# A change to a kernel

A Trainium2 kernel in Tile for eight cores. Each change is traced through the code before it is run; then its result is given, and at the end why.

## The inputs

From the reference program:

~~~python
D_MODEL = 1024
BATCH = 1
SEQ = 1024
DEPTH = 2
N_HEADS = D_MODEL // 128
QK_NOPE_DIM = 64
QK_ROPE_DIM = 32
QK_HEAD_DIM = QK_NOPE_DIM + QK_ROPE_DIM
V_HEAD_DIM = 64
ATTN_WIDTH = N_HEADS * V_HEAD_DIM
Q_LORA_RANK = D_MODEL // 4
KV_LORA_RANK = D_MODEL // 4
ROPE_THETA = 10000.0
Q_BLOCK = 128
FOURIER_WIDTH = D_MODEL // 2
FOURIER_GROUP_DIM = 128
N_FOURIER_GROUPS = FOURIER_WIDTH // FOURIER_GROUP_DIM
N_BRANCHES = 2
NORM_EPS = 1e-6
IN_WIDTH = (Q_LORA_RANK + KV_LORA_RANK + QK_ROPE_DIM + ATTN_WIDTH
            + 2 * FOURIER_WIDTH + N_BRANCHES * D_MODEL)
kernel_name = "hybrid_mla_fourier_gated_encoder"
_drawn_inputs = setup_float32
def setup_float32(seed: int = 0) -> dict:
    key = jax.random.key(0)
    ks = jax.random.split(key, 14)
    L, D = DEPTH, D_MODEL
    def nrm(k, shape, fan_in):
        return jax.random.normal(k, shape, jnp.float32) * fan_in ** -0.5
    def gain(k, shape):
        return 1.0 + 0.05 * jax.random.normal(k, shape, jnp.float32)
    return {
        "x": jax.random.normal(ks[0], (BATCH, SEQ, D), jnp.float32),
        "norm_g": gain(ks[1], (L, D)),
        "w_in": nrm(ks[2], (L, D, IN_WIDTH), D),
        "q_latent_g": gain(ks[3], (L, Q_LORA_RANK)),
        "kv_latent_g": gain(ks[4], (L, KV_LORA_RANK)),
        "w_uq": nrm(ks[5], (L, Q_LORA_RANK, N_HEADS * QK_HEAD_DIM), Q_LORA_RANK),
        "w_ukv": nrm(ks[6], (L, KV_LORA_RANK, N_HEADS * (QK_NOPE_DIM + V_HEAD_DIM)), KV_LORA_RANK),
        "q_head_g": gain(ks[7], (L, QK_HEAD_DIM)),
        "k_head_g": gain(ks[8], (L, QK_HEAD_DIM)),
        "w_attn_proj": nrm(ks[9], (L, ATTN_WIDTH, D), ATTN_WIDTH),
        "w_fourier_proj": nrm(ks[10], (L, FOURIER_WIDTH, D), FOURIER_WIDTH),
        "b_merge": 0.1 * jax.random.normal(ks[11], (L, N_BRANCHES, D), jnp.float32),
        "w_out": nrm(ks[12], (L, D, D), D) * (2 * DEPTH) ** -0.5,
    }
def setup_float32(seed=0):
    import zlib
    import numpy as np
    out = dict(_drawn_inputs(seed))
    spreads = {}
    factors = {'norm_g': 4.523,
     'q_latent_g': 8.0,
     'kv_latent_g': 8.0,
     'w_uq': 3.629,
     'w_ukv': 3.277,
     'q_head_g': 8.0,
     'k_head_g': 8.0,
     'w_attn_proj': 3.274,
     'b_merge': 8.0}
    for name, (base, spread) in spreads.items():
        noise = np.random.default_rng([zlib.crc32(name.encode()), seed]).standard_normal(out[name].shape)
        drawn = base * np.exp(spread * noise) if base else spread * noise
        out[name] = __import__('jax').numpy.asarray(drawn.astype(out[name].dtype))
    for name, factor in factors.items():
        out[name] = (out[name] * factor).astype(out[name].dtype)
    return out
def setup_inputs():
    return {k: jnp.asarray(v).astype(jnp.bfloat16) for k, v in setup_float32(0).items()}
~~~

## The kernel

This version passes the check below. Parts that the changes do not touch are left out, as marked.

~~~python
from collections import deque
import numpy as np
from concourse import mybir
import concourse.bass as bass
BF = mybir.dt.bfloat16
F32 = mybir.dt.float32
F16 = mybir.dt.float16
FR = mybir.dt.float32r
AF = mybir.ActivationFunctionType
OP = mybir.AluOpType
AX = mybir.AxisListType
GROUPS = [list(range(8))]
EPS = 1e-6
QK_SCALE = 96.0 ** -0.5
def input_shard_spec():
    return {}
def _tables():
    n = np.arange(128)
    t1 = np.zeros((128, 8, 16, 2))
    for r in range(8):
        k2 = r + 8 * np.arange(16)
        a = 2 * np.pi * np.outer(n, k2) / 128
# ... lines 23 to 48 left out
def kernel(tc, ins, outs):
# ... lines 50 to 55 left out
    ACT, DVE, POOL, PE = nc.scalar, nc.vector, nc.gpsimd, nc.tensor
# ... lines 57 to 63 left out
    ):
        def psW(name, shape=(128, 512), dt=F32):
            return pp.tile(list(shape), dt, name=name, tag="W", bufs=2)
        def psS(name, shape=(128, 512), dt=F32):
            return pp.tile(list(shape), dt, name=name, tag="S", bufs=2)
        def psT(name, shape=(128, 512), dt=F32):
            return pp.tile(list(shape), dt, name=name, tag="T", bufs=2)
        def psO(name, shape=(128, 512), dt=F32):
            return pp.tile(list(shape), dt, name=name, tag="O", bufs=1)
        def psM(name, shape=(128, 512), dt=F32):
            return pp.tile(list(shape), dt, name=name, tag="M", bufs=1)
        ACT.preload_act_table_set("natural_log_exp_and_others")
        xrow = cst.tile([128, 1024], BF, name="xrow")
# ... lines 77 to 80 left out
        e32 = cst.tile([128, 128], F32, name="e32")
        ACT.dma_start(out=e32[:], in_=e32_d[:, :])
        vec = cst.tile([48, 128], BF, name="vec")
        ACT.dma_start(out=vec[0:16, :], in_=ins["norm_g"].rearrange("l (k p) -> (l k) p", p=128))
        ACT.dma_start(out=vec[16:48, :], in_=ins["b_merge"].rearrange("l b (k p) -> (l b k) p", p=128))
        vec2 = cst.tile([4, 96], BF, name="vec2")
        ACT.dma_start(out=vec2[0:2, :], in_=ins["q_head_g"][:, :])
        ACT.dma_start(out=vec2[2:4, :], in_=ins["k_head_g"][:, :])
        vec3 = cst.tile([4, 256], BF, name="vec3")
        ACT.dma_start(out=vec3[0:2, :], in_=ins["q_latent_g"][:, :])
        ACT.dma_start(out=vec3[2:4, :], in_=ins["kv_latent_g"][:, :])
        W = [{}, {}]
        gated = {}
        def gate(key, inst):
            info = mybir.DependencyInfo(mybir.DependencyClass.Sync, mybir.DependencyReason.DATA)
            for d in gated.pop(key, []):
                tc.add_manual_dep(d.ins, inst.ins.name, info, reason="weights after the exchange")
        def load_lat(l):
            w = W[l]["lat"] = wp.tile([128, 8, 544], BF, name="w_lat")
            src = ins["w_in"][l].rearrange("(k p) c -> p k c", p=128)
            for i in range(8):
                nc.sync.dma_start(out=w[:, i, :], in_=src[:, i, 0:544])
        def load_up(l):
            w = W[l]["ukv"] = wp.tile([128, 2, 1024], BF, name="w_ukv")
            src = ins["w_ukv"][l].rearrange("(k p) c -> p k c", p=128)
            for i in range(2):
                nc.sync.dma_start(out=w[:, i, :], in_=src[:, i, :])
            w = W[l]["uq"] = wp.tile([128, 2, 768], BF, name="w_uq")
            src = ins["w_uq"][l].rearrange("(k p) c -> p k c", p=128)
            for i in range(2):
                nc.sync.dma_start(out=w[:, i, :], in_=src[:, i, :])
        items = [(l, nm) for l in range(2) for nm in ("u", "zf", "za", "g0", "g1", "g2", "g3", "fp", "ap", "o0", "o1")]
        ring = {"next": 0, "free": 8}
        COL0 = {"u": 1056, "zf": 1568, "za": 544, "g0": 3104, "g1": 3616, "g2": 2080, "g3": 2592, "o0": 0, "o1": 512}
        HELD = {(0, "g1"): 0, (0, "g2"): 0, (0, "g3"): 0, (0, "fp"): 0, (1, "ap"): 1, (1, "o0"): 1, (1, "o1"): 1}
        def load_ring(l, nm):
            held = gated.setdefault(HELD[(l, nm)], []) if (l, nm) in HELD else []
            if nm in ("fp", "ap"):
                w = wgp.tile([128, 4, 1024], BF, name="w_" + nm, tag="g")
# ... lines 120 to 123 left out
            else:
                w = wgp.tile([128, 8, 512], BF, name="w_" + nm, tag="g")
# ... lines 126 to 129 left out
            W[l][nm] = w
        def refill(done=0):
            ring["free"] += done
            while ring["next"] < len(items) and ring["free"] > 0:
                if items[ring["next"]] == (1, "u"):
                    load_lat(1)
                    load_up(1)
                load_ring(*items[ring["next"]])
                ring["next"] += 1
                ring["free"] -= 1
        load_lat(0)
        load_up(0)
        ctw = cst.tile([128, 192], F32, name="ctw")
# ... lines 143 to 145 left out
        t16 = cst.tile([128, 768], F16, name="t16")
# ... lines 147 to 151 left out
        idb = cst.tile([128, 128], BF, name="idb")
        DVE.tensor_copy(idb[:], e32[:])
        idr = cst.tile([128, 128], FR, name="idr")
        DVE.tensor_copy(idr[:], e32[:])
        id2r = cst.tile([128, 128], FR, name="id2r")
        DVE.tensor_scalar_mul(id2r[:], e32[:], 2.0)
        negi = cst.tile([128, 128], BF, name="negi")
        DVE.tensor_scalar_mul(negi[:], e32[:], -1.0)
        onesb = cst.tile([128, 2], BF, name="onesb")
        DVE.memset(onesb[:], 1.0)
        ones16 = cst.tile([128, 128], F16, name="ones16")
        POOL.memset(ones16[:], 1.0)
        epst = cst.tile([128, 1], F32, name="epst")
        POOL.memset(epst[:], EPS)
        nmp = cst.tile([128, 8, 128], BF, name="nmp")
        POOL.memset(nmp[:], 0.0)
        va = cst.tile([128, 8, 66], F16, name="va")
        POOL.memset(va[:, :, 64:66], 2.0)
        idh = cst.tile([128, 128], F16, name="idh")
        DVE.tensor_copy(idh[:], e32[:])
        recvK = cst.tile([128, 8, 128], FR, name="recvK")
        recvQ = [cst.tile([128, 8, 64], FR, name="recvQ%d" % h) for h in range(2)]
        recvO = [cst.tile([64, 8, 64], F16, name="recvO%d" % h) for h in range(2)]
        recvFV = cst.tile([128, 8, 16, 12], F16, name="recvFV")
        DVE.tensor_copy(recvK[96:97, :, :], ones16[96:97, :].unsqueeze(1).broadcast_to([1, 8, 128]))
        warm = cst.tile([128, 512], BF, name="warm")
# ... lines 178 to 183 left out
        vT = cst.tile([128, 48], F32, name="vT")
        DVE.tensor_copy(vT[:], vT_ps[:, 0:48])
        hb = cst.tile([128, 32], F32, name="hb")
        DVE.tensor_scalar_mul(hb[:], vT[:, 16:48], 0.5)
        xT = sb.tile([128, 8, 128], F32, name="xT", bufs=2)
# ... lines 189 to 193 left out
        def keep_warm():
            PE.matmul(psT("wm_ps")[:, :], warm[:, 0:128], warm[:], start=True, stop=True)
        filler = deque()
        posts = deque()
        def fill(n=1):
            for _ in range(n):
                late = list(posts)
                posts.clear()
                if filler:
                    filler.popleft()()
                for f in late:
                    f()
        tabs = []
        gl = cst.tile([128, 2, 512], BF, name="gl")
        gh = cst.tile([128, 4, 32], BF, name="gh")
        def latent_gain(l, eng):
            g_ps = psW("gl_ps")
            for i in range(2):
                PE.matmul(g_ps[:, 256 * i:256 * i + 256], idb[0:4, 2 * i + l:2 * i + l + 1].broadcast_to([4, 128]), vec3[:, :], start=True, stop=True)
            eng(gl[:, l, :], g_ps[:, :])
        def head_tables():
            h_ps = psT("h_ps", (128, 1024), BF)
            PE.transpose(h_ps[0:96, 0:4], vec2[:, :], idb[0:4, 0:4])
            hg = cst.tile([96, 4], F32, name="hg")
            DVE.tensor_copy(hg[:], h_ps[0:96, 0:4])
            gqk = cst.tile([96, 2], F32, name="gqk")
# ... lines 220 to 225 left out
            for l in range(2):
                tq = cst.tile([128, 64], F32, name="tq_%d" % l)
                tk = cst.tile([128, 64], F32, name="tk_%d" % l)
# ... lines 229 to 232 left out
        with tc.manual_schedule(engines={mybir.EngineType.PE, mybir.EngineType.Activation, mybir.EngineType.DVE}):
            for l in range(2):
                w = W[l]
                gT = vT[:, 8 * l:8 * l + 8]
                hi = sb.tile([128, 8, 128], BF, name="hi")
                lo = sb.tile([128, 8, 128], BF, name="lo")
                sq = sb.tile([128, 8, 128], BF, name="sq")
                lat = psO("lat")
                kp = psM("kp")
                st = sb.tile([128, 16], F32, name="st", bufs=2)
                dg = sb.tile([128, 128], F16, name="dg")
                def row_stats():
                    ms = psW("ms")
                    for k in range(8):
                        PE.matmul(ms[:, 0:2], sq[:, k, :], onesb[:], start=k == 0, stop=k == 7)
                    ACT.activation(st[:, 0:1], ms[:, 0:1], AF.Ln, scale=1.0 / 1024, bias=epst[:])
                    ACT.activation(st[:, 1:2], st[:, 0:1], AF.Exp, scale=-0.5)
                    DVE.tensor_scalar(st[:, 2:3], ms[:, 0:1], EPS / 1024, EPS * EPS, op0=OP.mult, op1=OP.add)
                    DVE.tensor_scalar_mul(dg[:], e32[:], st[:, 1:2])
                def lat_mm(k):
                    for part, src in enumerate((hi, lo)):
                        st, sp = part == 0 and k == 0, part == 1 and k == 7
                        PE.matmul(lat[:, :], src[:, k, :], w["lat"][:, k, 0:512], start=st, stop=sp)
                        PE.matmul(kp[:, 0:32], src[:, k, :], w["lat"][:, k, 512:544], start=st, stop=sp)
                def scale_x(k, src):
                    ACT.activation(hi[:, k, :], src, AF.Copy, scale=gT[:, k:k + 1])
                    DVE.scalar_tensor_tensor(lo[:, k, :], src, gT[:, k:k + 1], hi[:, k, :], op0=OP.mult, op1=OP.subtract)
# ... lines 260 to 272 left out
                else:
                    xn = sb.tile([128, 8, 128], F32, name="xT", bufs=2)
                    for k in range(8 + 2):
                        if k < 8:
                            if k % 4 == 0:
                                x_ps2 = psS("x_ps2")
                            c = k % 4
                            for i in range(8):
                                PE.matmul(x_ps2[:, 128 * c:128 * c + 128], W[0]["o%d" % (k // 4)][:, i, 128 * c:128 * c + 128], mT[:, i, :], start=i == 0, stop=i == 7)
                            if c == 3:
                                refill(1)
                            DVE.scalar_tensor_tensor(xn[:, k, :], x_ps2[:, 128 * c:128 * c + 128], 0.5, xT[:, k, :], op0=OP.mult, op1=OP.add)
                            scale_x(k, xn[:, k, :])
                            POOL.tensor_tensor(sq[:, k, :], xn[:, k, :], xn[:, k, :], op=OP.mult)
                            if k == 7:
                                ACT.preload_act_table_set("natural_log_exp_and_others")
                        if k >= 2:
                            if k == 9:
                                row_stats()
                            lat_mm(k - 2)
                    xT = xn
                gqk, tq, tk = tabs[l]
                xg = sb.tile([128, 4, 128], F32, name="xg")
# ... lines 296 to 300 left out
                rb = sb.tile([128, 128], F32, name="rb")
                ACT.copy(rb[:], rb_ps[:, 0:128])
                cg = sb.tile([128, 512], F32, name="cg")
                chi = sb.tile([128, 512], BF, name="chi")
                clo = sb.tile([128, 512], BF, name="clo")
                scr = sb.tile([128, 768], F32, name="scr")
                KV, QL = slice(256, 512), slice(0, 256)
# ... lines 308 to 312 left out
                hn = sb.tile([128, 8, 128], F16, name="hn")
# ... lines 314 to 316 left out
                cT = sb.tile([128, 8, 128], BF, name="cT")
# ... lines 318 to 325 left out
                kpe = sb.tile([128, 32], F32, name="kpe")
# ... lines 327 to 330 left out
                sqp = sb.tile([128, 32], F32, name="sqp")
# ... lines 332 to 334 left out
                for i in range(4):
                    PE.matmul(k_ps[:, :], cT[:, i, :], ukv[:, i % 2, :, 0:64], start=i == 0, stop=i == 3)
                q_ps = [psS("q_ps0"), psS("q_ps1")]
                for b in range(2):
                    for i in range(4):
                        PE.matmul(q_ps[b][:, 0:384], cT[:, 4 + i, :], w["uq"][:, i % 2, 384 * b:384 * b + 384], start=i == 0, stop=i == 3)
                v_ps = psT("v_ps")
                for i in range(4):
                    PE.matmul(v_ps[:, :], cT[:, i, :], ukv[:, i % 2, :, 64:128], start=i == 0, stop=i == 3)
                for k in range(4):
                    DVE.scalar_tensor_tensor(hn[:, k, :], xT[:, k, :], gT[:, k:k + 1], rb[:], op0=OP.mult, op1=OP.mult)
                POOL.tensor_scalar(st[:, 9:10], st[:, 4:5], 1.0 / 256, st[:, 2:3], op0=OP.mult, op1=OP.add)
                POOL.tensor_scalar_mul(st[:, 9:10], st[:, 9:10], EPS)
                kA = sb.tile([128, 32], F32, name="kA")
                kB = sb.tile([128, 32], F32, name="kB")
                POOL.tensor_tensor(kA[:], kpe[:], tk[:, 0:32], op=OP.mult)
                POOL.tensor_tensor(kB[:], kpe[:], tk[:, 32:64], op=OP.mult)
                POOL.tensor_tensor(kA[:, 0:16], kA[:, 0:16], kB[:, 16:32], op=OP.subtract)
                POOL.tensor_tensor(kA[:, 16:32], kA[:, 16:32], kB[:, 0:16], op=OP.add)
                ssh = sb.tile([128, 48], F32, name="ssh", bufs=2)
                sqk = sb.tile([128, 512], F32, name="sqk")
                qA = sb.tile([128, 8, 32], F32, name="qA")
                qB = sb.tile([128, 8, 32], F32, name="qB")
                qp = sb.tile([128, 8, 32], F32, name="qp")
                kn = sb.tile([128, 8, 96], FR, name="kn")
                qn = sb.tile([128, 8, 96], FR, name="qn")
                rk, rq, rkk = ssh[:, 24:32], ssh[:, 32:40], ssh[:, 40:48]
                qh_ = [q_ps[b][:, 0:384].rearrange("p (h c) -> p h c", c=96) for b in range(2)]
                def q_square(b):
                    ACT.activation(scr[:, 384 * b:384 * b + 384], q_ps[b][:, 0:384], AF.Square)
                    ACT.copy(qp[:, 4 * b:4 * b + 4, :], qh_[b][:, :, 64:96])
                    DVE.reduce_sum(ssh[:, 8 + 4 * b:12 + 4 * b], scr[:, 384 * b:384 * b + 384].rearrange("p (h c) -> p h c", c=96), axis=AX.X)
                    hs = slice(4 * b, 4 * b + 4)
                    POOL.tensor_tensor(qA[:, hs, :], qp[:, hs, :], tq[:, 0:32].unsqueeze(1).broadcast_to([128, 4, 32]), op=OP.mult)
                    POOL.tensor_tensor(qB[:, hs, :], qp[:, hs, :], tq[:, 32:64].unsqueeze(1).broadcast_to([128, 4, 32]), op=OP.mult)
                    POOL.tensor_tensor(qA[:, hs, 0:16], qA[:, hs, 0:16], qB[:, hs, 16:32], op=OP.subtract)
                    POOL.tensor_tensor(qA[:, hs, 16:32], qA[:, hs, 16:32], qB[:, hs, 0:16], op=OP.add)
                def q_rs(b):
                    c = slice(4 * b, 4 * b + 4)
                    ACT.activation(ssh[:, 16 + 4 * b:20 + 4 * b], ssh[:, 8 + 4 * b:12 + 4 * b], AF.Ln, scale=1.0 / 96, bias=st[:, 9:10])
                    ACT.activation(ssh[:, 32 + 4 * b:36 + 4 * b], ssh[:, 16 + 4 * b:20 + 4 * b], AF.Exp, scale=-0.5)
                def q_norm(b):
                    hs = slice(4 * b, 4 * b + 4)
                    DVE.tensor_tensor(qn[:, hs, 0:64], qh_[b][:, :, 0:64], rq[:, hs].unsqueeze(2).broadcast_to([128, 4, 64]), op=OP.mult)
                    DVE.tensor_tensor(qn[:, hs, 64:96], qA[:, hs, :], rq[:, hs].unsqueeze(2).broadcast_to([128, 4, 32]), op=OP.mult)
                ACT.activation(sqk[:], k_ps[:, :], AF.Square)
                DVE.reduce_sum(ssh[:, 0:8], sqk[:].rearrange("p (h c) -> p h c", c=64), axis=AX.X)
                DVE.tensor_scalar(ssh[:, 0:8], ssh[:, 0:8], st[:, 7:8], st[:, 8:9], op0=OP.mult, op1=OP.add)
                q_square(0)
                ACT.activation(ssh[:, 16:24], ssh[:, 0:8], AF.Ln, scale=1.0 / 96, bias=epst[:])
                ACT.activation(rk, ssh[:, 16:24], AF.Exp, scale=-0.5)
                DVE.tensor_scalar_mul(rkk, rk, st[:, 6:7])
                for b in range(2):
                    hs = slice(4 * b, 4 * b + 4)
                    DVE.tensor_tensor(
                        kn[:, hs, 0:64], k_ps[:, 256 * b:256 * b + 256].rearrange("p (h c) -> p h c", c=64),
                        rkk[:, hs].unsqueeze(2).broadcast_to([128, 4, 64]), op=OP.mult)
                    DVE.tensor_tensor(
                        kn[:, hs, 64:96], kA[:].unsqueeze(1).broadcast_to([128, 4, 32]),
                        rk[:, hs].unsqueeze(2).broadcast_to([128, 4, 32]), op=OP.mult)
                q_square(1)
                q_rs(0)
# ... lines 397 to 399 left out
                sendFV = sb.tile([128, 8, 16, 12], F16, name="sendFV")
                sendK = sb.tile([128, 8, 128], FR, name="sendK")
                sendQ = sb.tile([128, 2, 8, 64], FR, name="sendQ")
                us = sb.tile([128, 512], F16, name="us")
                u_ps = psW("u_ps")
                def u_mm(k0, k1):
                    for k in range(k0, k1):
                        PE.matmul(u_ps[:, :], hn[:, k, :], w["u"][:, k, :], start=k == 0, stop=k == 7)
                def head_T(src, b):
                    t_ps = psT("t_ps", (128, 4, 128), FR)
                    for i in range(4):
                        PE.transpose(t_ps[0:96, i, :], src[:, 4 * b + i, :], idr[:])
                    return t_ps[0:96, :, :].bitcast(F32)
                def four1(b):
                    a_ps = psW("a_ps")
                    for i in range(2):
                        PE.matmul(a_ps[:, 256 * i:256 * i + 256], us[:, 128 * (2 * b + i):128 * (2 * b + i) + 128], T1, start=True, stop=True)
                    ACT.copy(
                        sendFV[:, :, :, 4 * b:4 * b + 4].rearrange("p r c (j i) -> p j r c i", j=2),
                        a_ps[:, :].rearrange("p (j r c i) -> p j r c i", j=2, r=8, i=2))
                ACT.activation(sendFV[:, :, :, 8:12], v_ps[:, :].rearrange("p (h c i) -> p h c i", c=16, i=4), AF.Copy, scale=st[:, 6:7])
                u_mm(0, 2)
                t_ = head_T(kn, 0)
                ACT.copy(sendK[0:96, 0:4, :], t_)
                u_mm(2, 5)
                t_ = head_T(kn, 1)
                DVE.tensor_copy(sendK[0:96, 4:8, :], t_)
                with tc.collective(replica_groups=GROUPS, shared_outs=[recvK[:]], sems=1, stream="k") as cc:
                    (rv,) = cc.sems
                    inc = cc.remote_dma_broadcast_einops(recvK[0:96], sendK[0:96], remote_sem=rv, rearrange="R p S f -> S p R f")
                    cc.wait_inc(rv, inc, acquire=[recvK[0:96]])
                u_mm(5, 8)
                sq_out = [sendQ[0:96, :, 4 * b:4 * b + 4, :].rearrange("p t h r -> p h t r") for b in range(2)]
                t_ = head_T(qn, 0)
                ACT.activation(sq_out[0], t_.rearrange("p h (t r) -> p h t r", t=2), AF.Copy, scale=gqk[:, l:l + 1])
                ACT.copy(us[:], u_ps[:, :])
                t_ = head_T(qn, 1)
                DVE.tensor_scalar_mul(sq_out[1], t_.rearrange("p h (t r) -> p h t r", t=2), gqk[:, l:l + 1])
                for h in range(2):
                    with tc.collective(replica_groups=GROUPS, shared_outs=[recvQ[h][:]], sems=1, stream="q%d" % h) as cc:
                        (rv,) = cc.sems
                        inc = cc.remote_dma_broadcast_einops(recvQ[h][0:96], sendQ[0:96, h], remote_sem=rv, rearrange="R p S f -> S p R f")
                        cc.wait_inc(rv, inc, acquire=[recvQ[h][0:96]])
                four1(0)
                four1(1)
                with tc.collective(replica_groups=GROUPS, shared_outs=[recvFV[:]], sems=1, stream="fv") as cc:
                    (rv,) = cc.sems
                    inc = cc.remote_dma_broadcast_einops(
                        recvFV[:].rearrange("p s c i -> p s (c i)"), sendFV[:].rearrange("p s c i -> p s (c i)"),
                        remote_sem=rv, rearrange="R p S f -> S p R f")
                    cc.wait_inc(rv, inc, acquire=[recvFV[:]])
                refill(1)
                zs = {nm: sb.tile([128, 4, 128], F16, name="zs_" + nm) for nm in ("zf", "za")}
                tg = [sb.tile([128, 512], F16, name="tg%d" % j) for j in range(4)]
                mf = sb.tile([128, 2, 512], F16, name="mf")
                fz = sb.tile([128, 4, 128], F16, name="fz")
                gs = sb.tile([128, 4, 256], F16, name="gs")
                cur = {}
                def z_unit(nm, c, l=l, w=w, hn=hn, zs=zs, cur=cur):
                    if c == 0:
                        cur["z"] = psW("z_ps")
                    z_ps = cur["z"]
                    for k in range(8):
                        PE.matmul(z_ps[:, 128 * c:128 * c + 128], w[nm][:, k, 128 * c:128 * c + 128], hn[:, k, :], start=k == 0, stop=k == 7)
                    if c == 3:
                        refill(1)
                        tz = sb.tile([128, 512], F16, name="tz", bufs=2)
                        th = ACT.activation(tz[:], z_ps[:, :], AF.Tanh, scale=0.5)
                        if nm == "zf":
                            gate(l, th)
                        posts.append(lambda: DVE.scalar_tensor_tensor(zs[nm][:].rearrange("p c r -> p (c r)"), tz[:], 1.0, z_ps[:, :], op0=OP.add, op1=OP.mult))
                def g_unit(j, c, l=l, w=w, hn=hn, tg=tg, cur=cur):
                    if c % 2 == 0:
                        cur["g"] = psW("gp")
                    gp = cur["g"]
                    for k in range(8):
                        PE.matmul(gp[:, 128 * (c % 2):128 * (c % 2) + 128], w["g%d" % j][:, k, 128 * c:128 * c + 128], hn[:, k, :], start=k == 0, stop=k == 7)
                    if c % 2 == 1:
                        for i in range(2):
                            bi = 16 * l + (8, 12, 0, 4)[j] + c - 1 + i
                            ACT.activation(tg[j][:, 128 * (c - 1 + i):128 * (c + i)], gp[:, 128 * i:128 * i + 128], AF.Tanh, scale=0.5, bias=hb[:, bi:bi + 1])
                    if c == 3:
                        refill(1)
                def f2_unit(b, gs=gs):
                    g_ps = psW("g_ps")
                    for i in range(2):
                        for ri, tab in ((0, T2re), (1, T2im)):
                            PE.matmul(g_ps[:, 256 * i:256 * i + 256], recvFV[:].rearrange("p s c i -> p (s c) i")[:, :, 2 * (2 * b + i) + ri], tab,
                                      start=ri == 0, stop=ri == 1)
                    posts.append(lambda: DVE.tensor_copy(gs[:, 2 * b:2 * b + 2, :], g_ps[:, :].rearrange("p (g c) -> p g c", g=2)))
                def f3_unit(gs=gs, fz=fz, zs=zs):
                    f_ps = psW("f_ps")
                    for g_ in range(4):
                        for ri in range(2):
                            PE.matmul(f_ps[:, 128 * g_:128 * g_ + 128], gs[:, g_, 128 * ri:128 * ri + 128], tw[:, 128 * ri:128 * ri + 128], start=ri == 0, stop=ri == 1)
                    posts.append(lambda: DVE.tensor_tensor(fz[:].rearrange("p c r -> p (c r)"), f_ps[:, :], zs["zf"][:].rearrange("p c r -> p (c r)"), op=OP.mult))
                def y_unit(j, c2, w=w, fz=fz, tg=tg, mf=mf, cur=cur):
                    if c2 == 0:
                        cur["y"] = psW("yf_ps")
                    y_ps = cur["y"]
                    for c in (2 * c2, 2 * c2 + 1):
                        for k in range(4):
                            PE.matmul(y_ps[:, 128 * c:128 * c + 128], w["fp"][:, k, 512 * j + 128 * c:512 * j + 128 * c + 128], fz[:, k, :], start=k == 0, stop=k == 3)
                    if c2 == 1:
                        if j == 1:
                            refill(1)
                        posts.append(lambda: DVE.scalar_tensor_tensor(mf[:, j, :], tg[j][:], 1.0, y_ps[:, :], op0=OP.add, op1=OP.mult))
                for nm in ("zf", "za"):
                    for c in range(4):
                        filler.append(lambda nm=nm, c=c, f=z_unit: f(nm, c))
                for j in range(2):
                    for c in range(4):
                        filler.append(lambda j=j, c=c, f=g_unit: f(j, c))
                for b in range(2):
                    filler.append(lambda b=b, f=f2_unit: f(b))
                for c in range(4):
                    filler.append(lambda j=2, c=c, f=g_unit: f(j, c))
                filler.append(f3_unit)
                for c in range(4):
                    filler.append(lambda j=3, c=c, f=g_unit: f(j, c))
                for j in range(2):
                    for c2 in range(2):
                        filler.append(lambda j=j, c=c2, f=y_unit: f(j, c))
                fill(7)
                POOL.tensor_copy(va[:, :, 0:64].rearrange("p s (c i) -> p s c i", i=4), recvFV[:, :, :, 8:12])
                mx = sb.tile([128, 8, 2], F32, name="mx", bufs=2)
                sendO = sb.tile([64, 2, 8, 64], F16, name="sendO")
                def pass1(t, hf):
                    s_ps = psS("s_ps")
                    q_t = recvQ[t // 4][0:96, 2 * (t % 4):2 * (t % 4) + 2, :]
                    PE.matmul(s_ps[:, :], q_t, recvK[0:96, 4 * hf:4 * hf + 4, :], start=True, stop=True)
                    DVE.reduce_max(mx[:, t, hf:hf + 1], s_ps[:, :], axis=AX.X)
                def rowmax(qd):
                    ts_ = slice(2 * qd, 2 * qd + 2)
                    DVE.tensor_reduce(nmp[:, ts_, 96:97], mx[:, ts_, :], axis=AX.X, op=OP.max)
                def maxrow(qd):
                    m_ps = psM("m_ps")
                    for i in range(2):
                        PE.matmul(m_ps[:, 128 * i:128 * i + 128], nmp[:, 2 * qd + i, :], negi[:], start=True, stop=True)
                    c0 = 4 * (qd % 2)
                    ACT.copy(recvQ[qd // 2][96:97, c0:c0 + 4, :], m_ps[96:97, 0:256].rearrange("p (t r) -> p t r", t=4))
                pts, o_tiles = {}, {}
                def scores(n):
                    qd, p = n // 4, n % 4
                    c0 = 4 * (qd % 2)
                    st_ps = psT("st_ps")
                    for i in range(2):
                        PE.matmul(st_ps[:, 256 * i:256 * i + 256], recvK[0:97, 2 * p + i, :], recvQ[qd // 2][0:97, c0:c0 + 4, :], start=True, stop=True)
                    pts[n] = ptp.tile([128, 512], F16, name="pt")
                    ACT.activation(pts[n][:], st_ps[:, :], AF.Exp, scale=QK_SCALE)
                def pv(n):
                    qd, p = n // 4, n % 4
                    if p == 0:
                        o_tiles[qd] = psO("o_ps")
                    o_ps = o_tiles[qd]
                    for i in range(2):
                        kt = 2 * p + i
                        for t in range(2):
                            PE.matmul(
                                o_ps[:, 128 * t:128 * t + 66], pts[n][:, 256 * i + 128 * t:256 * i + 128 * t + 128], va[:, kt, :],
                                start=kt == 0 and t == 0, stop=kt == 7, skip_group_check=True)
                    if p == 3:
                        ov = o_ps[:, 0:256].rearrange("p (t c) -> p t c", t=2)
                        rec = sb.tile([128, 2], F32, name="rec", bufs=2)
                        DVE.reciprocal(rec[:], ov[:, :, 64])
                        on = sb.tile([128, 2, 64], F16, name="on", bufs=2)
                        DVE.tensor_tensor(on[:], ov[:, :, 0:64], rec[:].unsqueeze(2).broadcast_to([128, 2, 64]), op=OP.mult)
                        o_tiles[qd] = on
                def out_T(qd):
                    oT_ps = psM("oT_ps", (64, 256), F16)
                    for t in range(2):
                        PE.transpose(oT_ps[:, 128 * t:128 * t + 128], o_tiles[qd][:, t, :], idh[:])
                    c0 = 4 * (qd % 2)
                    DVE.tensor_copy(sendO[:, qd // 2, c0:c0 + 4, :], oT_ps[:, :].rearrange("p (t r) -> p t r", t=4))
                    if qd % 2 == 1:
                        h = qd // 2
                        with tc.collective(replica_groups=GROUPS, shared_outs=[recvO[h][:]], sems=1, stream="o%d" % h) as cc:
                            (rv,) = cc.sems
                            inc = cc.remote_dma_broadcast_einops(recvO[h][:], sendO[:, h], remote_sem=rv, rearrange="R p S f -> S p R f")
                            cc.wait_inc(rv, inc, acquire=[recvO[h][:]])
                for n in range(4):
                    pass1(n // 2, n % 2)
# ... lines 582 to 585 left out
                maxrow(0)
                pass1(2, 1)
                fill(2)
                for n in range(18):
                    if n < 16:
                        scores(n)
                    if n < 10:
                        pass1((n + 6) // 2, n % 2)
                        if n % 4 == 1:
                            rowmax(1 + n // 4)
                    if n % 2 == 0 and len(filler) > 4:
                        fill(2)
                    if n >= 2:
                        pv(n - 2)
                    if n % 4 == 2 and n < 12:
                        maxrow(1 + n // 4)
                    if n % 4 == 2 and n >= 6:
                        out_T(n // 4 - 1)
                out_T(3)
                fill(1)
                if l == 0:
                    latent_gain(1, ACT.copy)
                if l == 1:
                    xr = sb.tile([128, 8, 128], FR, name="xr", tag="sendK")
                    POOL.tensor_copy(xr[:], xT[:])
                    f_out = []
                    for j in range(2):
                        f_out.append(psT("f_out"))
                        for c in range(4):
                            PE.matmul(f_out[j][:, 128 * c:128 * c + 128], xr[:, 4 * j + c, :], id2r[:], start=c == 0, stop=False, skip_group_check=True)
                fill(len(filler) + 1)
                oz = sb.tile([128, 4, 128], F16, name="oz")
                for h in range(2):
                    ro = recvO[h][:].rearrange("p (a b) r -> p a b r", b=2)
                    for b in range(2):
                        DVE.tensor_tensor(oz[64 * b:64 * b + 64, :, 64 * h:64 * h + 64], ro[:, :, b, :], zs["za"][64 * b:64 * b + 64, :, 64 * h:64 * h + 64], op=OP.mult)
                mT = sb.tile([128, 8, 128], F16, name="mT")
                for j in range(2):
                    y_ps = psS("ya_ps")
                    for c in range(4):
                        for k in range(4):
                            PE.matmul(y_ps[:, 128 * c:128 * c + 128], w["ap"][:, k, 512 * j + 128 * c:512 * j + 128 * c + 128], oz[:, k, :], start=k == 0, stop=k == 3)
                    if j == 1:
                        refill(1)
                    ma = sb.tile([128, 512], F16, name="ma", bufs=2)
                    for c2 in range(2):
                        s_ = slice(256 * c2, 256 * c2 + 256)
                        DVE.scalar_tensor_tensor(ma[:, s_], tg[2 + j][:, s_], 1.0, y_ps[:, s_], op0=OP.add, op1=OP.mult)
                        DVE.tensor_tensor(
                            mT[:, 4 * j + 2 * c2:4 * j + 2 * c2 + 2, :].rearrange("p c r -> p (c r)"), ma[:, s_], mf[:, j, s_], op=OP.add)
                if l == 1:
                    for j in range(2):
                        for k in range(8):
                            PE.matmul(f_out[j][:, :], mT[:, k, :], w["o%d" % j][:, k, :], start=False, stop=k == 7, skip_group_check=True)
                        so = sb.tile([128, 512], BF, name="so", bufs=2)
                        ACT.activation(so[:], f_out[j][:, :], AF.Copy, scale=0.5)
                        ga = wgp.tile([128, 8, 512], BF, name="ga", tag="g")
                        with tc.collective(replica_groups=GROUPS, shared_outs=[ga[:]], sems=1, stream="f%d" % j) as cc:
                            (rv,) = cc.sems
                            inc = cc.remote_dma_broadcast_einops(ga[:], so[:], remote_sem=rv, repeat="R p f -> S p R f")
                            cc.wait_inc(rv, inc, acquire=[ga[:]])
                        nc.sync.dma_start(
                            out=outs[0][0].rearrange("(r e) d -> r e d", e=8)[:, :, 512 * j:512 * j + 512], in_=ga[:])
~~~

## The check

Each version is built for the chip and then run in the instruction-level simulator with its race detector on. The run must end, and the outputs must be finite and agree with the reference within bounds. A version can fail by a data race, a semaphore race, a deadlock, NaN or inf, wrong values, a read of memory that it has not written, or a refusal by the build. The simulator fills memory that was never written with NaN and refuses most reads of bytes that still belong to an earlier tile. Tile gives a tile its slot at its first write; tiles of one tag take their slots in the order in which the code first writes them, while other ready work may be reordered; a deadlock over slots is found when the kernel is built.

## Change 1, to the kernel above

~~~diff
--- before.py
+++ after.py
@@ -109,7 +109,7 @@
             src = ins["w_uq"][l].rearrange("(k p) c -> p k c", p=128)
             for i in range(2):
                 nc.sync.dma_start(out=w[:, i, :], in_=src[:, i, :])
-        items = [(l, nm) for l in range(2) for nm in ("u", "zf", "za", "g0", "g1", "g2", "g3", "fp", "ap", "o0", "o1")]
+        items = [(l, nm) for l in range(2) for nm in ("u", "zf", "za", "g0", "g1", "g2", "fp", "g3", "ap", "o0", "o1")]
         ring = {"next": 0, "free": 8}
         COL0 = {"u": 1056, "zf": 1568, "za": 544, "g0": 3104, "g1": 3616, "g2": 2080, "g3": 2592, "o0": 0, "o1": 512}
         HELD = {(0, "g1"): 0, (0, "g2"): 0, (0, "g3"): 0, (0, "fp"): 0, (1, "ap"): 1, (1, "o0"): 1, (1, "o1"): 1}
@@ -274,18 +274,15 @@
                     xn = sb.tile([128, 8, 128], F32, name="xT", bufs=2)
                     for k in range(8 + 2):
                         if k < 8:
-                            if k % 4 == 0:
-                                x_ps2 = psS("x_ps2")
+                            x_ps2 = psS("x_ps2")
                             c = k % 4
                             for i in range(8):
-                                PE.matmul(x_ps2[:, 128 * c:128 * c + 128], W[0]["o%d" % (k // 4)][:, i, 128 * c:128 * c + 128], mT[:, i, :], start=i == 0, stop=i == 7)
+                                PE.matmul(x_ps2[:, 0:128], W[0]["o%d" % (k // 4)][:, i, 128 * c:128 * c + 128], mT[:, i, :], start=i == 0, stop=i == 7)
                             if c == 3:
                                 refill(1)
-                            DVE.scalar_tensor_tensor(xn[:, k, :], x_ps2[:, 128 * c:128 * c + 128], 0.5, xT[:, k, :], op0=OP.mult, op1=OP.add)
+                            DVE.scalar_tensor_tensor(xn[:, k, :], x_ps2[:, 0:128], 0.5, xT[:, k, :], op0=OP.mult, op1=OP.add)
                             scale_x(k, xn[:, k, :])
                             POOL.tensor_tensor(sq[:, k, :], xn[:, k, :], xn[:, k, :], op=OP.mult)
-                            if k == 7:
-                                ACT.preload_act_table_set("natural_log_exp_and_others")
                         if k >= 2:
                             if k == 9:
                                 row_stats()
@@ -338,7 +335,7 @@
                 for b in range(2):
                     for i in range(4):
                         PE.matmul(q_ps[b][:, 0:384], cT[:, 4 + i, :], w["uq"][:, i % 2, 384 * b:384 * b + 384], start=i == 0, stop=i == 3)
-                v_ps = psT("v_ps")
+                v_ps = psO("v_ps")
                 for i in range(4):
                     PE.matmul(v_ps[:, :], cT[:, i, :], ukv[:, i % 2, :, 64:128], start=i == 0, stop=i == 3)
                 for k in range(4):
@@ -356,8 +353,8 @@
                 qA = sb.tile([128, 8, 32], F32, name="qA")
                 qB = sb.tile([128, 8, 32], F32, name="qB")
                 qp = sb.tile([128, 8, 32], F32, name="qp")
-                kn = sb.tile([128, 8, 96], FR, name="kn")
-                qn = sb.tile([128, 8, 96], FR, name="qn")
+                kn = [sb.tile([128, 4, 96], FR, name="kn%d" % b) for b in range(2)]
+                qn = [sb.tile([128, 4, 96], FR, name="qn%d" % b) for b in range(2)]
                 rk, rq, rkk = ssh[:, 24:32], ssh[:, 32:40], ssh[:, 40:48]
                 qh_ = [q_ps[b][:, 0:384].rearrange("p (h c) -> p h c", c=96) for b in range(2)]
                 def q_square(b):
@@ -375,8 +372,8 @@
                     ACT.activation(ssh[:, 32 + 4 * b:36 + 4 * b], ssh[:, 16 + 4 * b:20 + 4 * b], AF.Exp, scale=-0.5)
                 def q_norm(b):
                     hs = slice(4 * b, 4 * b + 4)
-                    DVE.tensor_tensor(qn[:, hs, 0:64], qh_[b][:, :, 0:64], rq[:, hs].unsqueeze(2).broadcast_to([128, 4, 64]), op=OP.mult)
-                    DVE.tensor_tensor(qn[:, hs, 64:96], qA[:, hs, :], rq[:, hs].unsqueeze(2).broadcast_to([128, 4, 32]), op=OP.mult)
+                    DVE.tensor_tensor(qn[b][:, :, 0:64], qh_[b][:, :, 0:64], rq[:, hs].unsqueeze(2).broadcast_to([128, 4, 64]), op=OP.mult)
+                    DVE.tensor_tensor(qn[b][:, :, 64:96], qA[:, hs, :], rq[:, hs].unsqueeze(2).broadcast_to([128, 4, 32]), op=OP.mult)
                 ACT.activation(sqk[:], k_ps[:, :], AF.Square)
                 DVE.reduce_sum(ssh[:, 0:8], sqk[:].rearrange("p (h c) -> p h c", c=64), axis=AX.X)
                 DVE.tensor_scalar(ssh[:, 0:8], ssh[:, 0:8], st[:, 7:8], st[:, 8:9], op0=OP.mult, op1=OP.add)
@@ -387,10 +384,10 @@
                 for b in range(2):
                     hs = slice(4 * b, 4 * b + 4)
                     DVE.tensor_tensor(
-                        kn[:, hs, 0:64], k_ps[:, 256 * b:256 * b + 256].rearrange("p (h c) -> p h c", c=64),
+                        kn[b][:, :, 0:64], k_ps[:, 256 * b:256 * b + 256].rearrange("p (h c) -> p h c", c=64),
                         rkk[:, hs].unsqueeze(2).broadcast_to([128, 4, 64]), op=OP.mult)
                     DVE.tensor_tensor(
-                        kn[:, hs, 64:96], kA[:].unsqueeze(1).broadcast_to([128, 4, 32]),
+                        kn[b][:, :, 64:96], kA[:].unsqueeze(1).broadcast_to([128, 4, 32]),
                         rk[:, hs].unsqueeze(2).broadcast_to([128, 4, 32]), op=OP.mult)
                 q_square(1)
                 q_rs(0)
@@ -405,10 +402,16 @@
                 def u_mm(k0, k1):
                     for k in range(k0, k1):
                         PE.matmul(u_ps[:, :], hn[:, k, :], w["u"][:, k, :], start=k == 0, stop=k == 7)
+                def zf_unit(c):
+                    if c == 0:
+                        zf_ps.append(psM("zf_ps"))
+                    for k in range(8):
+                        PE.matmul(zf_ps[0][:, 128 * c:128 * c + 128], w["zf"][:, k, 128 * c:128 * c + 128], hn[:, k, :], start=k == 0, stop=k == 7)
+                zf_ps = []
                 def head_T(src, b):
                     t_ps = psT("t_ps", (128, 4, 128), FR)
                     for i in range(4):
-                        PE.transpose(t_ps[0:96, i, :], src[:, 4 * b + i, :], idr[:])
+                        PE.transpose(t_ps[0:96, i, :], src[b][:, i, :], idr[:])
                     return t_ps[0:96, :, :].bitcast(F32)
                 def four1(b):
                     a_ps = psW("a_ps")
@@ -417,22 +420,23 @@
                     ACT.copy(
                         sendFV[:, :, :, 4 * b:4 * b + 4].rearrange("p r c (j i) -> p j r c i", j=2),
                         a_ps[:, :].rearrange("p (j r c i) -> p j r c i", j=2, r=8, i=2))
-                ACT.activation(sendFV[:, :, :, 8:12], v_ps[:, :].rearrange("p (h c i) -> p h c i", c=16, i=4), AF.Copy, scale=st[:, 6:7])
+                zf_unit(0)
                 u_mm(0, 2)
                 t_ = head_T(kn, 0)
                 ACT.copy(sendK[0:96, 0:4, :], t_)
-                u_mm(2, 5)
+                zf_unit(1)
                 t_ = head_T(kn, 1)
                 DVE.tensor_copy(sendK[0:96, 4:8, :], t_)
                 with tc.collective(replica_groups=GROUPS, shared_outs=[recvK[:]], sems=1, stream="k") as cc:
                     (rv,) = cc.sems
                     inc = cc.remote_dma_broadcast_einops(recvK[0:96], sendK[0:96], remote_sem=rv, rearrange="R p S f -> S p R f")
                     cc.wait_inc(rv, inc, acquire=[recvK[0:96]])
-                u_mm(5, 8)
+                u_mm(2, 8)
                 sq_out = [sendQ[0:96, :, 4 * b:4 * b + 4, :].rearrange("p t h r -> p h t r") for b in range(2)]
                 t_ = head_T(qn, 0)
                 ACT.activation(sq_out[0], t_.rearrange("p h (t r) -> p h t r", t=2), AF.Copy, scale=gqk[:, l:l + 1])
                 ACT.copy(us[:], u_ps[:, :])
+                zf_unit(2)
                 t_ = head_T(qn, 1)
                 DVE.tensor_scalar_mul(sq_out[1], t_.rearrange("p h (t r) -> p h t r", t=2), gqk[:, l:l + 1])
                 for h in range(2):
@@ -440,6 +444,8 @@
                         (rv,) = cc.sems
                         inc = cc.remote_dma_broadcast_einops(recvQ[h][0:96], sendQ[0:96, h], remote_sem=rv, rearrange="R p S f -> S p R f")
                         cc.wait_inc(rv, inc, acquire=[recvQ[h][0:96]])
+                zf_unit(3)
+                ACT.activation(sendFV[:, :, :, 8:12], v_ps[:, :].rearrange("p (h c i) -> p h c i", c=16, i=4), AF.Copy, scale=st[:, 6:7])
                 four1(0)
                 four1(1)
                 with tc.collective(replica_groups=GROUPS, shared_outs=[recvFV[:]], sems=1, stream="fv") as cc:
@@ -464,9 +470,7 @@
                     if c == 3:
                         refill(1)
                         tz = sb.tile([128, 512], F16, name="tz", bufs=2)
-                        th = ACT.activation(tz[:], z_ps[:, :], AF.Tanh, scale=0.5)
-                        if nm == "zf":
-                            gate(l, th)
+                        ACT.activation(tz[:], z_ps[:, :], AF.Tanh, scale=0.5)
                         posts.append(lambda: DVE.scalar_tensor_tensor(zs[nm][:].rearrange("p c r -> p (c r)"), tz[:], 1.0, z_ps[:, :], op0=OP.add, op1=OP.mult))
                 def g_unit(j, c, l=l, w=w, hn=hn, tg=tg, cur=cur):
                     if c % 2 == 0:
@@ -504,9 +508,12 @@
                         if j == 1:
                             refill(1)
                         posts.append(lambda: DVE.scalar_tensor_tensor(mf[:, j, :], tg[j][:], 1.0, y_ps[:, :], op0=OP.add, op1=OP.mult))
-                for nm in ("zf", "za"):
-                    for c in range(4):
-                        filler.append(lambda nm=nm, c=c, f=z_unit: f(nm, c))
+                tz = sb.tile([128, 512], F16, name="tz", bufs=2)
+                gate(l, ACT.activation(tz[:], zf_ps[0][:, :], AF.Tanh, scale=0.5))
+                DVE.scalar_tensor_tensor(zs["zf"][:].rearrange("p c r -> p (c r)"), tz[:], 1.0, zf_ps[0][:, :], op0=OP.add, op1=OP.mult)
+                refill(1)
+                for c in range(4):
+                    filler.append(lambda c=c, f=z_unit: f("za", c))
                 for j in range(2):
                     for c in range(4):
                         filler.append(lambda j=j, c=c, f=g_unit: f(j, c))
@@ -514,13 +521,14 @@
                     filler.append(lambda b=b, f=f2_unit: f(b))
                 for c in range(4):
                     filler.append(lambda j=2, c=c, f=g_unit: f(j, c))
-                filler.append(f3_unit)
-                for c in range(4):
-                    filler.append(lambda j=3, c=c, f=g_unit: f(j, c))
+                    if c == 1:
+                        filler.append(f3_unit)
                 for j in range(2):
                     for c2 in range(2):
                         filler.append(lambda j=j, c=c2, f=y_unit: f(j, c))
-                fill(7)
+                for c in range(4):
+                    filler.append(lambda j=3, c=c, f=g_unit: f(j, c))
+                fill(3)
                 POOL.tensor_copy(va[:, :, 0:64].rearrange("p s (c i) -> p s c i", i=4), recvFV[:, :, :, 8:12])
                 mx = sb.tile([128, 8, 2], F32, name="mx", bufs=2)
                 sendO = sb.tile([64, 2, 8, 64], F16, name="sendO")
@@ -586,14 +594,13 @@
                 maxrow(0)
                 pass1(2, 1)
                 fill(2)
-                for n in range(18):
-                    if n < 16:
-                        scores(n)
+                for n in range(16):
+                    scores(n)
                     if n < 10:
                         pass1((n + 6) // 2, n % 2)
                         if n % 4 == 1:
                             rowmax(1 + n // 4)
-                    if n % 2 == 0 and len(filler) > 4:
+                    if n % 2 == 0 and len(filler) > 6:
                         fill(2)
                     if n >= 2:
                         pv(n - 2)
@@ -601,48 +608,53 @@
                         maxrow(1 + n // 4)
                     if n % 4 == 2 and n >= 6:
                         out_T(n // 4 - 1)
+                pv(14)
+                fill(1)
+                pv(15)
+                fill(1)
                 out_T(3)
-                fill(1)
                 if l == 0:
                     latent_gain(1, ACT.copy)
                 if l == 1:
                     xr = sb.tile([128, 8, 128], FR, name="xr", tag="sendK")
                     POOL.tensor_copy(xr[:], xT[:])
                     f_out = []
-                    for j in range(2):
-                        f_out.append(psT("f_out"))
-                        for c in range(4):
-                            PE.matmul(f_out[j][:, 128 * c:128 * c + 128], xr[:, 4 * j + c, :], id2r[:], start=c == 0, stop=False, skip_group_check=True)
+                    for p in range(4):
+                        f_out.append((psT if p < 2 else psS)("f_out"))
+                        for c in range(2):
+                            PE.matmul(f_out[p][:, 128 * c:128 * c + 128], xr[:, 2 * p + c, :], id2r[:], start=c == 0, stop=False, skip_group_check=True)
                 fill(len(filler) + 1)
+                if l == 0:
+                    ACT.preload_act_table_set("natural_log_exp_and_others")
                 oz = sb.tile([128, 4, 128], F16, name="oz")
                 for h in range(2):
                     ro = recvO[h][:].rearrange("p (a b) r -> p a b r", b=2)
                     for b in range(2):
                         DVE.tensor_tensor(oz[64 * b:64 * b + 64, :, 64 * h:64 * h + 64], ro[:, :, b, :], zs["za"][64 * b:64 * b + 64, :, 64 * h:64 * h + 64], op=OP.mult)
                 mT = sb.tile([128, 8, 128], F16, name="mT")
-                for j in range(2):
-                    y_ps = psS("ya_ps")
-                    for c in range(4):
+                for p in range(4):
+                    j, c2 = p // 2, p % 2
+                    y_ps = psW("ya_ps")
+                    for c in range(2):
                         for k in range(4):
-                            PE.matmul(y_ps[:, 128 * c:128 * c + 128], w["ap"][:, k, 512 * j + 128 * c:512 * j + 128 * c + 128], oz[:, k, :], start=k == 0, stop=k == 3)
-                    if j == 1:
+                            PE.matmul(y_ps[:, 128 * c:128 * c + 128], w["ap"][:, k, 256 * p + 128 * c:256 * p + 128 * c + 128], oz[:, k, :], start=k == 0, stop=k == 3)
+                    if p == 3:
                         refill(1)
-                    ma = sb.tile([128, 512], F16, name="ma", bufs=2)
-                    for c2 in range(2):
-                        s_ = slice(256 * c2, 256 * c2 + 256)
-                        DVE.scalar_tensor_tensor(ma[:, s_], tg[2 + j][:, s_], 1.0, y_ps[:, s_], op0=OP.add, op1=OP.mult)
-                        DVE.tensor_tensor(
-                            mT[:, 4 * j + 2 * c2:4 * j + 2 * c2 + 2, :].rearrange("p c r -> p (c r)"), ma[:, s_], mf[:, j, s_], op=OP.add)
+                    ma = sb.tile([128, 256], F16, name="ma", bufs=2)
+                    s_ = slice(256 * c2, 256 * c2 + 256)
+                    DVE.scalar_tensor_tensor(ma[:], tg[2 + j][:, s_], 1.0, y_ps[:, 0:256], op0=OP.add, op1=OP.mult)
+                    DVE.tensor_tensor(mT[:, 2 * p:2 * p + 2, :].rearrange("p c r -> p (c r)"), ma[:], mf[:, j, s_], op=OP.add)
                 if l == 1:
-                    for j in range(2):
+                    for p in range(4):
+                        j, c2 = p // 2, p % 2
                         for k in range(8):
-                            PE.matmul(f_out[j][:, :], mT[:, k, :], w["o%d" % j][:, k, :], start=False, stop=k == 7, skip_group_check=True)
-                        so = sb.tile([128, 512], BF, name="so", bufs=2)
-                        ACT.activation(so[:], f_out[j][:, :], AF.Copy, scale=0.5)
-                        ga = wgp.tile([128, 8, 512], BF, name="ga", tag="g")
-                        with tc.collective(replica_groups=GROUPS, shared_outs=[ga[:]], sems=1, stream="f%d" % j) as cc:
+                            PE.matmul(f_out[p][:, 0:256], mT[:, k, :], w["o%d" % j][:, k, 256 * c2:256 * c2 + 256], start=False, stop=k == 7, skip_group_check=True)
+                        so = sb.tile([128, 256], BF, name="so", bufs=2)
+                        ACT.activation(so[:], f_out[p][:, 0:256], AF.Copy, scale=0.5)
+                        ga = wgp.tile([128, 8, 256], BF, name="ga", tag="g")
+                        with tc.collective(replica_groups=GROUPS, shared_outs=[ga[:]], sems=1, stream="f%d" % p) as cc:
                             (rv,) = cc.sems
                             inc = cc.remote_dma_broadcast_einops(ga[:], so[:], remote_sem=rv, repeat="R p f -> S p R f")
                             cc.wait_inc(rv, inc, acquire=[ga[:]])
                         nc.sync.dma_start(
-                            out=outs[0][0].rearrange("(r e) d -> r e d", e=8)[:, :, 512 * j:512 * j + 512], in_=ga[:])
+                            out=outs[0][0].rearrange("(r e) d -> r e d", e=8)[:, :, 256 * p:256 * p + 256], in_=ga[:])
~~~

### Trace

1. Hunks in order.
- `items` puts `fp` before `g3` (tag "g").
- `x_ps2` becomes one S tile per k, columns 0:128, and its table preload goes.
- `v_ps` moves from T to O.
- `kn`/`qn` become lists of two [128,4,96] tiles.
- `zf_unit` accumulates into an M tile between `u_mm` and `head_T` calls. The v copy into `sendFV` moves later.
- The zf tanh, `gate` and multiply leave the filler. The filler is reordered and `fill(7)` becomes `fill(3)`.
- The loop is 16 trips, with `pv(14)` and `pv(15)` outside it.
- `f_out` becomes four tiles (T,T,S,S), `ya_ps` moves to W in quarters, and there are four `ga` exchanges of 256 columns.

2. Ring order. Do the `refill(1)` calls still free items in load order? Calls now run: u after the fv exchange, zf after its multiply, za at c=3, g0, g1, g2 at c=3, fp at j=1 c2=1, g3 at c=3, ap at p=3, then o0 and o1 at k=3 and k=7 of layer 1. The new list is u, zf, za, g0, g1, g2, fp, g3, ap, o0, o1. The two sequences agree, so item n+8 waits for the slot of item n, whose last reader is already in the code.

3. Gate. In layer 0 the first eight loads include g1, g2, fp and g3, all held on key 0, and the tanh `gate(l, ACT.activation(tz[:], zf_ps[0]...` releases them. Does that tanh need any held load? It needs `w["zf"]`, item 1, and `hn`; neither is held. In layer 1, item 19 (ap) is loaded at free 12, which is the u refill, before `gate(1)`. Item 20 (o0) is now loaded after `gate`, so it only loses its hold. ap takes the slot of (1,"u"), whose reads end with `u_mm(2, 8)`. No cycle forms.

4. `x_ps2`. Trip k=0 writes S tile 0, k=1 tile 1, and k=2 needs the first slot back. Its only reader is the DVE op of k=0, printed before it. k=7 is the same with k=5. Weights still use 128*c and `xn[:, k, :]` is indexed by k, so values hold. Each tile carries one group with `start=i == 0`.

5. `v_ps` in O, one slot. The previous tenant is `lat`; its readers are partly in left-out lines, but all of those precede the v matmuls, and no printed line after them reads `lat`. PE waits only on earlier work. Next tenant is `o_ps` in `pv(0)`, long after the ACT copy of `v_ps`. That copy uses `st[:, 6:7]`, which the earlier `rkk` line already reads. `sendFV` columns 8:12 are written before the fv collective.

6. `zf_ps` in M, one slot. Earlier `kp` has no printed reader after the v matmuls. If `k_ps` (line left out) were in M, its last reads, the `kn` ops, still precede. The list `zf_ps = []` is set before `zf_unit(0)` is called. Four groups of 128 columns run one after another in the bank; the c=1 `start` clears bits of a finished group, not data, as the Trainium skill page on PSUM states. u_mm is a different bank, so its open group keeps its bits. Next M tenant is `m_ps`, after the tanh and the multiply in code. Are all eight `hn` chunks written when `zf_unit(0)` reads them? Chunks 0..3 are printed; the old code read 2..7 a few lines later with no `hn` write in between, so every writer precedes.

7. `kn`/`qn`. Writers are `kn[b][:, :, 0:64]`, `kn[b][:, :, 64:96]` and the `qn` pair in `q_norm`; the reader is `src[b][:, i, :]`. Head 4b+i maps to tile b, slot i. Names `kn0` and `kn1` differ, as with `recvQ%d`. Total bytes are unchanged. The calls of `q_norm` lie in left-out lines, which the diff does not alter.

8. T tag. Without `v_ps`, the four `t_ps` alternate, and each is copied before the tile two later is written.

9. Filler count: 4 za + 4 g0 + 4 g1 + 2 f2 + 4 g2 + 1 f3 + 4 y + 4 g3 = 27; after `fill(3)`, 24. The left-out lines may take a few; with none, 22 enter the loop and eight even trips leave 6: y(1,0), y(1,1), g3×4.

10. Posts. A post is emitted after the next unit. f2(0)'s copy comes after f2(1), f2(1)'s after g2 c=0, so `gs` is complete before f3, which follows g2 c=1. f3 falls between two `gp` tiles, since c=2 allocates a new one. The `fz` product is emitted after g2 c=2, before y(0,0), and `zs["zf"]` was written before the filler began. `tg[0]` and `tg[1]` are ready for the y posts.

11. W slots around `latent_gain(1)`. After the two `fill(1)` calls y(1)'s post is pending, holding one slot; y(0)'s post is already emitted, so `gl_ps` takes that one. Then g3 c=0 needs a slot: `gl_ps` frees by an ACT copy already emitted, or y(1) by a DVE op emitted right after g3's matmuls. Could that be circular? Nothing ahead of that DVE op waits for g3 c=0, whose only reader is the tanh at c=1 on ACT. An odd hidden count leaves g3 c=0 live with y(1)'s post emitted, which also leaves a slot.

12. Loop tail. `pv(n-2)` covers 0..13 inside, then 14 and 15. `pts[14]` and `pts[15]` come from `scores` at n=14 and 15. `out_T` runs at 6, 10, 14 and after, so quarters 0..3 each go out once.

13. Tail of layer 1. `f_out` 0 and 1 take both T slots after `scores(15)`, 2 and 3 both S slots after the last `pass1`; no T or S tile follows, because `ya_ps` is now in W. For p: c=0 has `start=True`, c=1 finds clear bits and overwrites, and the eight later matmuls add over 0:256. Chunks 2p+c and weight columns 256*c2 of o_j match output columns 256p..256p+255. `ya_ps` uses `ap` columns 256p+128c and writes `mT` 2p, 2p+1, equal to the old 4j+2*c2; `tg[3]` is complete because `fill(len(filler) + 1)` drains g3.

14. Four `ga`. Items 14..21 hold the ring at the end; `ga` 0..3 follow g0, g1, g2 and fp, all read out earlier. Shapes agree: [128,8,256] from [128,256], and the output slice 256p covers 1024 columns. Each exchange has its own stream name `f%d`, its own semaphore and an acquire wait before the output DMA. `so` with two bufs waits for the earlier send.

15. Preload. The moved call follows the last tanh of layer 0; afterwards ACT only copies until Ln/Exp of layer 1. The ScalarE page says the compiler back end loads sets before activations that need them.

16. Weighing. No step found a fault. The riskiest new access is `zf_unit` in the single M slot, closed by `gate(l, ACT.activation(tz[:], zf_ps[0][:, :]...` and the multiply standing before the first `maxrow`. Next is the W tag with a pending post at `latent_gain`, closed in step 11. The forecast is a pass, with residual doubt over left-out lines.

Verdict before the run: it passes the check (chance of passing: 85 in 100).

### Result

The version passed the check.

## Why change 1 passed

A near version read memory that it had not written, or went out of bounds:

~~~text
concourse.bass_interp.WorkerFailure: Worker process crashed during simulation: 1 (exit code 1), 2 (exit code 1), 3 (exit code 1), 4 (exit code 1), 5 (exit code 1), 6 (exit code 1), 7 (exit code 1), 8 (exit code 1)
Worker 1 raised RuntimeError: Attempt to read data for sbuf tensor fz_625 (id: 90) accessed memory that's uninitialized
(The other workers' errors are in this exception's `raised`, and on stderr.)
~~~

From that version to this one:

~~~diff
--- before.py
+++ after.py
@@ -522,5 +522,6 @@
                 for c in range(4):
                     filler.append(lambda j=2, c=c, f=g_unit: f(j, c))
-                filler.append(f3_unit)
+                    if c == 1:
+                        filler.append(f3_unit)
                 for j in range(2):
                     for c2 in range(2):
~~~

The easiest place to break is the order of filler units around `f3_unit`. By its own code, `fill` copies `posts` to `late`, runs the next unit, and only then emits the `late` work. So the DVE write of `fz`, which `f3_unit` puts in `posts`, is emitted one unit after `f3_unit` itself. Moving g3 behind the y units took away the four units that separated f3 from y in the earlier kernel.

In the near version `filler.append(f3_unit)` stands after all four g2 units, so the next unit is y(0,0). Its matmuls take `fz[:, k, :]` as an operand before the write of `fz` is emitted. The message names `fz_625` as uninitialized; those matmuls are the only reads of `fz` in the printed code. Tile orders accesses as the code traces them, so it cannot put a later write ahead of an earlier read.

This version queues f3 under `if c == 1:`. The order is g2 c=1, f3, g2 c=2, then the `fz` post, then g2 c=3 and y(0,0). The inputs hold too: the `gs` copies are emitted after f2(1) and after g2 c=0, and `zs["zf"]` is written before the filler list is built. How many units each `fill` call takes does not alter this order.

On a chip. No chip run of this version is shown, and a pass in the simulator leaves that open.

The trace in hindsight. The forecast was right. Step 10 decided it: "The `fz` product is emitted after g2 c=2, before y(0,0)" is the placement in which the near version differs. Step 5 understates its reliance with "partly": no reader of `lat` is printed at all. Recounted with the printed `fill` calls alone: 27 units, 24 after `fill(3)`, 22 after the printed `fill(2)`, 6 left after eight even trips (fewer if left-out lines fill too); ring items 14 to 21 at the end, with `ap` of layer 1 as item 19. Step 16 called the single M slot the riskiest access, though the near run shows the one-unit delay of `fz` was the closer margin. Steps 5, 6, 7 and 9 leaned partly on left-out lines (readers of `lat` and `kp`, the `q_norm` calls, hidden fills). The pass settles those doubts for the simulator.

To carry over. When units of a queue with delayed posts are reordered, list unit and post in emitted order and check that at least one other unit stands between a unit whose post writes a tile and the first unit that reads it.
